# A change to a kernel

A Trainium2 kernel in raw Bass. Each change is traced through the code before it is run; then its result is given, and at the end why.

## The inputs

From the reference program:

~~~python
D_MODEL = 1024
BATCH = 1
SEQ = 512
DEPTH = 2
GRID_W = 64
CTX_LEN = 256
MIX_WIDTH = D_MODEL
F_GROUPS = 4
F_CH = MIX_WIDTH // 2 // F_GROUPS
F_WIDTH = F_GROUPS * F_CH
H_DIFF = 4
DH = MIX_WIDTH // 2 // H_DIFF // 2
DV = 2 * DH
QK_WIDTH = H_DIFF * 2 * DH
ATT_WIDTH = H_DIFF * DV
F0 = 0
Q0 = F0 + F_WIDTH
K0 = Q0 + QK_WIDTH
V0 = K0 + QK_WIDTH
G0 = V0 + ATT_WIDTH
EVEN_IN = G0 + MIX_WIDTH
CONV_WIDTH = MIX_WIDTH
CONV_K = 3
ODD_IN = 4 * CONV_WIDTH
N_EVEN = (DEPTH + 1) // 2
N_ODD = DEPTH // 2
ROPE_BASE = 10000.0
Q_BLOCK = 128
EPS = 1e-6
ATTN_SCALE = DH ** -0.5
HEAD_DIM = 64
A_HEADS = 8
A_KV = 2
B_HEADS = 8
B_KV = 2
C_HEADS = 16
D_FF = 2816
WINDOW = 128
NA_KH = 8
NA_KW = 16
ROPE_THETA = 10000.0
EVEN_IN_2 = (A_HEADS + 2 * A_KV + B_HEADS + 2 * B_KV) * HEAD_DIM
EVEN_OUT = (A_HEADS + B_HEADS) * HEAD_DIM
ODD_IN_2 = 3 * C_HEADS * HEAD_DIM
ODD_OUT = C_HEADS * HEAD_DIM
NEG_INF = -1e30
_drawn_inputs = setup_inputs
def setup_inputs(seed=0):
    out = dict(first_inputs(seed))
    for name, value in second_inputs(seed + 1).items():
        if name != "x":
            out[name + "_2"] = value
    return out
def setup_inputs(seed=0):
    import zlib
    import numpy as np
    out = dict(_drawn_inputs(seed))
    spreads = {}
    factors = {'even_q_norm': 8.0,
     'even_k_norm': 8.0,
     'even_lambda_q1': 8.0,
     'even_subln': 6.927,
     'mix_norm_2': 2.692,
     'a_q_norm_2': 8.0,
     'a_k_norm_2': 8.0,
     'b_sink_2': 64.0,
     'c_rel_bias_2': 7.107}
    for name, (base, spread) in spreads.items():
        noise = np.random.default_rng([zlib.crc32(name.encode()), seed]).standard_normal(out[name].shape)
        drawn = base * np.exp(spread * noise) if base else spread * noise
        out[name] = __import__('jax').numpy.asarray(drawn.astype(out[name].dtype))
    for name, factor in factors.items():
        out[name] = (out[name] * factor).astype(out[name].dtype)
    return out
~~~

## The kernel

This version passes the check below. Parts that the changes do not touch are left out, as marked.

~~~python
import math
from contextlib import ExitStack
import concourse.bass as bass
from concourse import mybir
import numpy as np
P = 128
F32 = mybir.dt.float32
F32R = mybir.dt.float32r
ALU = mybir.AluOpType
ACT = mybir.ActivationFunctionType
AX = mybir.AxisListType
D = 1024
TOK = 512
CTX = 256
KEYS = TOK + CTX
DH = 64
DFF = 2816
# ... lines 18 to 21 left out
KT = D // P
JT = DFF // P
GW = 8 * P
RAW = 4
# ... lines 26 to 82 left out
def in_two(ap):
    return ap.rearrange("p (a b) -> p a b", b=P)
def build(nc, wstream, vecs, lams, xt, ctxt, cmat, rope, dft, wmask, nmask, nbias, out):
    with ExitStack() as ctx:
        def sb(name, shape, dt=F32):
            return ctx.enter_context(nc.sbuf_tensor(name, shape, dt))
        def sem(name):
            return ctx.enter_context(nc.semaphore(name))
        raw = sb("raw", [P, RAW, GW])
        w_hi = sb("w_hi", [P, SPLIT, GW], F32R)
        w_lo = sb("w_lo", [P, SPLIT, GW], F32R)
        ar = sb("ar", [P, 30720], F32R)
        x = sb("x", [P, KT, TOK])
        vec = sb("vec", [P, NVEC])
        mat = sb("mat", [P, 5, P])
        rt = sb("rt", [P, 4, TOK])
        tb = sb("tb", [P, 8, TOK])
        nb = sb("nb", [P, 5, TOK])
        par = sb("par", [P, 120])
# ... lines 102 to 107 stand in the diff
        acc, sd, rstd = nb[:, 2, :], nb[:, 3, :], nb[:, 4, :]
        HALF = TOK // 2
        def area(off, a, b):
            return ar[:, off:off + a * b].rearrange("p (a b) -> p a b", a=a)
        def flat(ap):
            return ap.rearrange("p a b -> p (a b)")
# ... lines 114 to 117 left out
        FAB = [[area(22528 + 2048 * b + 1024 * s, 4, 256) for s in range(2)] for b in range(2)]
# ... lines 119 to 123 left out
        PTA = [[area(3072 * b + 1536 * s, 6, 2 * P) for s in range(2)] for b in range(2)]
        YA = [area(6144 + 4096 * s, KT, TOK) for s in range(2)]
        H = [area(4096 * s, KT, TOK) for s in range(2)]
        A_FFN = [area(8192 + JT * TOK * s, JT, TOK) for s in range(2)]
# ... lines 128 to 132 left out
        E_PT = [[area(4096 * b + 2048 * s, 4, TOK) for s in range(2)] for b in range(2)]
        Y2 = [area(22528 + 4096 * s, KT, TOK) for s in range(2)]
        O_V = ar[:, 8192:17408].rearrange("p (z k q c) -> p z k q c", z=18, k=4, q=2)
        O_Y = [[ar[:, 8192 + 1024 * hp + TOK * s:8192 + 1024 * hp + TOK * (s + 1)] for hp in range(KT)] for s in range(2)]
# ... lines 137 to 139 left out
        O_H = [area(17408 + 4096 * s, KT, TOK) for s in range(2)]
        O_P = [tb[:, :, :].rearrange("p a b -> p (a b)")[:, 3 * P * i:3 * P * (i + 1)] for i in range(10)]
        def bias_buffer(hp):
            if hp % 2:
                return nb[:, 0:2, :].rearrange("p a b -> p (a b)")[:, 0:6 * P]
# ... lines 145 to 151 left out
        def sum0(u):
            return tiny[:, 32 + u:33 + u]
        C_WIN = tb[:, 3, 0:KT * 38].rearrange("p (k c) -> p k c", k=KT)
# ... lines 155 to 161 stand in the diff
            return 2 if v < 14 else 3
        def pair_late(w):
            return [v for v in (w - 3, w - 2) if 0 <= v < 32 and v + late(v) == w]
# ... lines 165 to 182 left out
        VA_BANKS = (0, 1, 2, 4, 5, 3)
# ... lines 184 to 205 left out
        s_ld = {n: sem("loaded_" + n) for n in ("vec", "mat", "x", "ctx", "rope", "rope2", "dft", "dftc", "x2", "wmask", "lams",
# ... lines 207 to 234 left out
        at = {n: sem("attn_" + n) for n in ("s", "mx", "e", "r", "p0", "p", "t", "hi", "lo", "o", "ob", "osq", "oss",
                                            "oln", "ors", "y", "yhi", "ylo", "dg", "oad", "c")}
        bt = {n: sem("attn2_" + n) for n in ("s", "mx", "e", "sink", "r", "p", "t", "hi", "lo", "o", "yhi", "ylo")}
        ct = {n: sem("attn3_" + n) for n in ("s", "mx", "e", "p", "t", "hi", "lo", "o", "yhi", "y0", "ylo", "qk_hi", "bm", "r")}
# ... lines 239 to 245 stand in the diff
                        ("odd_in", 32), ("odd_out", 8), ("ffn0", 52), ("even2", 12), ("even2_out", 8),
                        ("ffn1", 52), ("ffn2", 52), ("odd2_v", 8), ("odd2_qk", 16), ("odd2_out", 8),
                        ("ffn3", 52)]:
            TILE0[name] = tiles
            tiles += n
        FFN_X = {"ffn0": "n2", "ffn1": "n4", "ffn2": "n5", "ffn3": "n7"}
        FFN_NEXT = {"ffn0": "n3", "ffn1": "n5", "ffn2": "n6", "ffn3": "n8"}
# ... lines 253 to 258 stand in the diff
                    return KT if what in ("hi", "lo") else 0
                if k == "n0" and what == "t":
                    return 0
                if what in ("ss", "ln", "rs"):
# ... lines 263 to 268 stand in the diff
        block = ctx.enter_context(nc.Block())
        def xtile(m):
            return x[:, m, :] if isinstance(m, int) else x[:, bass.ds(m, 1), :].rearrange("p o n -> p (o n)")
# ... lines 272 to 318 left out
        def _(pool):
            pool.memset(still[:, :], 0.0).then_inc(s_still, 1)
            pool.wait_ge(s_still, 1)
            def split(g, n, t=0, guard=True, pairs=False, after=None):
                j = n % RAW
                src, hi, lo = raw[:, j, :], weights(0, n, t), weights(1, n, t)
                if pairs:
                    src = axial(src)
                    hi, lo = (w.rearrange("p (h x c) -> p h x c", x=32, c=2) for w in (hi, lo))
# ... lines 328 to 335 left out
            def split_half(g, n, half, nth):
                j, cols = n % RAW, slice(half * TOK, (half + 1) * TOK)
# ... lines 338 to 351 left out
            def split_apart(half):
                cols = slice(half * TOK, (half + 1) * TOK)
# ... lines 354 to 376 left out
            def bias_mask(w):
                hp, j = divmod(w, 4)
# ... lines 379 to 472 left out
        def _(pe):
# ... lines 474 to 478 left out
            def group(bank, n, rhs, ready=None, t=0, kn=KT, k0=0, first=True, last=True,
                      middle=None):
# ... lines 481 to 517 left out
                    mm.then_inc(s_group, 1)
            def sum_squares_late(norm, bank=7):
                pe.wait_ge(ns["acc"], norm0(norm, "acc") + KT - 1)
# ... lines 521 to 531 stand in the diff
                    pe.wait_ge(s_ld["mat"], 16)
                    sum_squares("n0")
                if p == 5:
# ... lines 535 to 538 left out
                for c in range(4):
                    i, kk = 2 * p + c // 2, c % 2
                    k, q = 2 * (i % 4) + kk, i // 4
                    mm = pe.matmul(pb[32 * c:32 * c + 32, 0, :], C_WIN[:, k, 6 - 2 * q:38 - 2 * q],
                                   ADA0[p % 4][:, c * TOK:(c + 1) * TOK], start=(p == 0),
# ... lines 544 to 549 stand in the diff
                    pe.wait_ge(s_raw[g % RAW], ring_count(g))
                    q = i // 4
                    for kk in range(2):
# ... lines 553 to 557 left out
            def fold_rows(src, bank):
                for q in range(4):
                    mm = pe.matmul(pb[:, bank, 8 * q:8 * q + 8], src[:, q * P:(q + 1) * P], fold, start=True, stop=True)
                mm.then_inc(s_turned, 1)
# ... lines 562 to 567 stand in the diff
                group(m % 4, SPL0["gate_in"] + m, lambda b, k: HA[b][:, k, 0:TOK],
                      middle=(lambda: sum_squares("n0c", 6, CTX)) if m == 3 else None)
            def by_parity(ap):
# ... lines 571 to 583 left out
            def fourier2(g):
# ... lines 585 to 587 left out
                elif g == 0:
                    pe.wait_ge(ns["rs"], norm0("n0c", "rs") + 1)
# ... lines 590 to 676 left out
            def scores_a(u):
# ... lines 678 to 681 left out
                for i, (a, b) in enumerate(PASSES):
                    for n0, n1, bank in ((0, TOK, 4), (TOK, KEYS, 5)):
                        for m in range(2):
                            rows = slice(64 * m, 64 * m + 64)
# ... lines 686 to 789 left out
            for m in range(8):
                bank_free(TILE0["odd_out"] + m)
                group(m % 4, SPL0["odd_out"] + m, lambda b, k: YO[b][:, k, :],
                      (lambda k: pe.wait_ge(ht["ylo"], k + 1)) if m == 0 else None)
            def ffn(name):
                n0, t0, norm, i = SPL0[name], TILE0[name], FFN_X[name], FFN_NUM[name]
# ... lines 796 to 802 stand in the diff
                        group(j, n0 + j, lambda b, k: H[b][:, k, :], None, t * 4)
                with pe.Fori(0, 2) as t:
                    for m in range(4):
                        bank_free(t0 + 44 + m, t * 4)
                        for c in range(3):
                            pe.wait_ge(ft["alo"], JT * i + min(8 * c + 8, JT))
                            group(m, n0 + 44 + 3 * m + c, lambda b, k: A_FFN[b][:, k, :], None, t * 12,
                                  kn=min(8, JT - 8 * c), k0=8 * c, first=(c == 0), last=(c == 2))
# ... lines 811 to 813 left out
            def even2_tile(m):
                bank_free(TILE0["even2"] + m)
                def extras():
                    if m == 1:
                        sum_squares("n3", 5)
                    if 1 <= m <= 10:
                        qk_extra(12 + m - 1)
                group(m % 4, SPL0["even2"] + m, lambda b, k: H[b][:, k, :], h_ready("n3") if m == 0 else None,
                      middle=extras)
# ... lines 823 to 833 left out
            def scores_b(w):
# ... lines 835 to 837 left out
                elif w >= 18:
                    pe.wait_ge(bt["mx"], w - 1)
                lo, hi = (0, 4) if g == 0 else (chunks_of(j)[0], chunks_of(j)[-1] + 1)
                for q, (a, b) in enumerate(PASSES):
                    for side in range(2):
                        rows = slice(64 * side, 64 * side + 64)
# ... lines 844 to 889 left out
            for w in range(32 + 5):
# ... lines 891 to 910 left out
                if w == 34:
                    pe.wait_ge(bt["mx"], 31)
# ... lines 913 to 921 left out
            for half in range(2):
                pe.wait_ge(s_ev, TILE0["odd2_v"])
                if half == 1:
                    pe.wait_ge(ns["rs"], norm0("n6", "rs") + 1)
                    pe.wait_ge(s_rcol, 2)
                for i in range(4):
                    n = SPL0["odd2_v"] + 4 * half + i
                    arrived(n)
                    for kk in range(2):
                        k = 2 * i + kk
                        if half == 0:
                            pe.wait_ge(ns["lo"], norm0("n6x", "lo") + k + 1)
                            if k == 3:
                                sum_squares("n6")
                                pe.wait_ge(s_accp, 1)
                                for t in range(4):
                                    mm = pe.matmul(pb[:, 6, t:t + 1], accp[:, t * P:(t + 1) * P], ones[:, 0:1],
# ... lines 939 to 942 left out
                                mm = pe.matmul(pb[:, 4 * half + t, :], H[a][:, k, t * P:(t + 1) * P],
                                               W[b][:, n % SPLIT, kk * TOK:(kk + 1) * TOK],
                                               start=(k == 0 and q == 0), stop=(k == KT - 1 and q == 2))
# ... lines 946 to 960 stand in the diff
            def turn_c(w):
# ... lines 962 to 983 stand in the diff
                mm.then_inc(ct["o"], 1)
            def qk_piece(n):
                m, piece = divmod(n, 4)
                if piece == 0:
                    pe.wait_ge(s_ev, TILE0["odd2_qk"] + (m - 1 if m > 1 else -4))
                    arrived(SPL0["odd2_qk"] + m)
                    if m == 0:
                        pe.wait_ge(ns["lo"], norm0("n6", "lo") + KT)
# ... lines 992 to 997 left out
            def out_c(m, k):
                n = SPL0["odd2_out"] + m
                if k == 0:
                    if m < 2:
                        pe.wait_ge(s_ev, TILE0["odd2_qk"] + 15 + m)
                    else:
                        pe.wait_ge(ct["mx"], 64)
                    arrived(n)
                pe.wait_ge(ct["ylo"], 4 * k + 4)
# ... lines 1007 to 1037 left out
        def _(act):
# ... lines 1039 to 1130 left out
            def qk_rotate(c, bank):
                out = rotated(c)
                for i in range(4):
                    to, of = 32 * i, 32 * (i ^ 1)
# ... lines 1135 to 1185 left out
            for u in range(23):
# ... lines 1187 to 1193 left out
                if u - 1 in SUMS_AT:
                    h = SUMS_AT.index(u - 1)
                    act.wait_ge(at["oss"], h + 1)
                    act.activation(nb[:, 2, :], pb[:, 2, :], ACT.Ln, scale=1.0 / P).then_inc(at["oln"], 1)
                    act.wait_ge(at["oln"], h + 1)
                    act.activation(nb[:, 3, :], nb[:, 2, :], ACT.Exp, scale=-0.5).then_inc(at["ors"], 1)
                if u - 2 in SUMS_AT:
                    h = SUMS_AT.index(u - 2)
                    act.wait_ge(at["y"], h + 1)
                    act.activation(YA[0][:, 4 + h, :], nb[:, 4, :], ACT.Copy).then_inc(at["yhi"], 1)
# ... lines 1204 to 1207 left out
                if u < 16:
                    if u >= 2:
                        act.wait_ge(at["t"], 2 * (u - 2) + 2)
                    for m in range(2):
                        act.wait_ge(at["mx"], 2 * u + m + 1)
# ... lines 1213 to 1225 left out
                if 1 <= u < 5:
                    act.activation(YA[0][:, u - 1, :], x[:, u - 1, :], ACT.Copy).then_inc(at["yhi"], 1)
            act.wait_ge(at["ylo"], 8)
# ... lines 1229 to 1231 left out
            def next_norm(norm, m, evacuated):
                act.wait_ge(s_ev, evacuated)
                if norm == "n6":
                    gain = vcol("mix_g", 8 + m)
                    act.activation(inner(H[0][:, m, :]), inner_columns(x[:, m, :]), ACT.Copy, scale=gain)
                    act.activation(edges(H[0][:, m, :]), edge_columns(x[:, m, :]), ACT.Copy, scale=gain)\
                        .then_inc(ns["hi"], 1)
                if norm in LATER:
# ... lines 1240 to 1242 left out
                    act.activation(tile(H[0], m), xtile(m), ACT.Copy, scale=scale).then_inc(ns["hi"], 1)
            def tail(norm, tile0):
                for m in range(8):
                    next_norm(norm, m, tile0 + m + 1)
                    norm_square(norm, m, x[:, m, :])
# ... lines 1248 to 1253 stand in the diff
                    act.wait_ge(ns["t"], norm0(norm, "t") + k + 1)
                    dst, src = H[0][:, k, :], pb[:, 5 + k % 2, :] if norm == "n1" else tb[:, k % 2, :]
                    if permute:
                        dst, src = col_order(O_H[0][:, k, :]), by_column(src)
                    if permute and k == 6:
                        v_rows_hi(0)
                    if shift is None:
                        act.activation(dst, src, ACT.Copy).then_inc(ns["hi"], 1)
                    else:
                        act.activation(dst, src, ACT.Identity, bias=par[:, shift + k:shift + k + 1])\
                            .then_inc(ns["hi"], 1)
            tail("n1", TILE0["even_out"])
            hi_tiles("n1", 56)
            with act.Fori(0, 8) as t:
# ... lines 1268 to 1270 left out
                act.activation(tile(YO[0], t), tb[:, 6, :], ACT.Copy).then_inc(ht["yhi"], 1)
            act.preload_act_table_set(LN_EXP)
            tail("n2", TILE0["odd_out"])
            def ffn(name):
                t0, i, nxt = TILE0[name], FFN_NUM[name], FFN_NEXT[name]
                with act.Fori(0, JT // 2) as t:
                    for j in range(2):
                        act.wait_ge(s_ev, t * 4 + (t0 + 2 * j + 1))
                        act.activation(tb[:, 2 + j, :], tb[:, j, :], ACT.Silu).then_inc(ft["s"], 1)
                        act.wait_ge(ft["a"], t * 2 + (JT * i + j + 1))
# ... lines 1281 to 1306 left out
            def v_hi(i):
                act.wait_ge(s_vt, i + 1)
                act.wait_ge(s_zero, 2 * (i + 1))
                for side in range(2):
                    cols = slice(64 * side, 64 * side + 64)
# ... lines 1312 to 1367 left out
            def load_bias(hp):
                act.dma_start(bias_buffer(hp).rearrange("p (h c) -> p h c", h=2),
                              nbias[2 * hp:2 * hp + 2].rearrange("h p c -> p h c")).then_inc(s_nb[hp % 2], 16)
            def qk_hi(m):
                i, w = divmod(m, 2)
                if i >= 2:
                    act.wait_ge(ct["s"], 8 * (i - 1))
                act.wait_ge(s_group, SPL0["odd2_qk"] + m + 1)
                act.activation(O_QK[i % 2][w][0], pb[:, m % 2, :], ACT.Copy, scale=-SCALE if w == 0 else 1.0)\
                    .then_inc(ct["qk_hi"], 1)
# ... lines 1378 to 1381 left out
            for w in range(32 + 5):
                if w % 2 == 1 and (w + 3) // 2 < 16:
                    qk_hi((w + 3) // 2)
                if w >= 6 and w % 2 == 0:
                    half = (w - 6) // 2
                    hp, which = divmod(half, 2)
                    act.wait_ge(ct["o"], 2 * half + 2)
# ... lines 1389 to 1395 stand in the diff
                    for side in range(2):
                        p, col = O_P[2 * (v % 5) + side][:, 0:2 * P], 40 + 2 * (v % 4) + side
                        act.activation(p, p, ACT.Copy, scale=tiny[:, col:col + 1]).then_inc(ct["p"], 1)
                if 2 <= w < 34:
                    v = w - 2
                    j = v % 4
                    if v % 2 == 0 and v >= 4:
                        act.wait_ge(ct["o"], 2 * (v // 2 - 1))
                    for side in range(2):
# ... lines 1405 to 1411 stand in the diff
                    for side in range(2):
                        act.wait_ge(ct["mx"], 2 * w + side + 1)
                        p, col = O_P[2 * (w % 5) + side][:, 0:2 * P], 2 * (w % 4) + side
                        act.activation(p, p, ACT.Exp, scale=-1.0, bias=tiny[:, 8 + col:9 + col],
                                       accum_out=tiny[:, 16 + col:17 + col]).then_inc(ct["e"], 1)
                    if j == 3 and hp + 2 < 8:
                        load_bias(hp + 2)
            tail("n7", TILE0["odd2_out"])
            ffn("ffn3")
            for k in range(KT):
                act.wait_ge(ns["t"], norm0("n8", "t") + k + 1)
# ... lines 1423 to 1425 left out
        def _(dve):
# ... lines 1427 to 1431 left out
            def norm_add(norm, k, n=TOK):
                dve.wait_ge(ns["sq"], norm0(norm, "sq") + k + 1)
                if k == 0:
                    dve.tensor_copy(acc[:, 0:n], sq[0][:, 0:n]).then_inc(ns["acc"], 1)
                else:
                    dve.wait_ge(ns["acc"], norm0(norm, "acc") + k)
                    dve.tensor_tensor(acc[:, 0:n], acc[:, 0:n], sq[k % 2][:, 0:n], ALU.add)\
                        .then_inc(ns["acc"], 1)
# ... lines 1440 to 1443 left out
            dve.tensor_scalar(tiny[:, 48:56], vec[:, VEC["sink"]:VEC["sink"] + 8], -1.0, None, ALU.mult).then_inc(s_sinks, 1)
            dve.wait_ge(s_sinks, 1)
            dve.wait_ge(s_ld["x"], 16)
# ... lines 1447 to 1452 stand in the diff
            for k in range(KT):
                dve.tensor_tensor(x[:, k, :], x[:, k, :], rstd, ALU.mult).then_inc(s_xr, 1)
            dve.wait_ge(s_turned, 1)
# ... lines 1456 to 1459 left out
            def modulation(which):
                link(dve.tensor_tensor(by_chunk(par[:, 32 + 8 * which:40 + 8 * which]), both[:, which, 0:2],
                                       by_chunk(vec[:, ada_b:ada_b + 8]), ALU.add))
                link(dve.tensor_tensor(by_chunk(pb[:, 5, 64:72]), both[:, which, 2:4],
                                       by_chunk(vec[:, ada_b + 8:ada_b + 16]), ALU.add))
                dve.scalar_tensor_tensor(par[:, 16 + 8 * which:24 + 8 * which], pb[:, 5, 64:72], 1.0,
                                         vec[:, norm_g:norm_g + 8], ALU.add, ALU.mult).then_inc(s_par, 1)
                dve.wait_ge(s_par, which + 1)
            modulation(0)
            def norm_now(norm, k, src, rs, scale, t_buf):
                if k >= 2:
                    dve.wait_ge(ns["lo"], norm0(norm, "lo") + k - 1)
                dve.scalar_tensor_tensor(t_buf, src, scale, rs, ALU.mult, ALU.mult).then_inc(ns["t"], 1)
            def norm_lo(norm, k, dst_lo, dst_hi, t_buf, shift=None):
                dve.wait_ge(ns["hi"], norm0(norm, "hi") + k + 1)
                if shift is None:
                    dve.wait_ge(ns["t"], norm0(norm, "t") + k + 1)
                    dve.tensor_tensor(dst_lo, t_buf, dst_hi, ALU.subtract).then_inc(ns["lo"], 1)
                else:
                    dve.wait_ge(ns["t"], norm0(norm, "t") + k + 1)
                    dve.scalar_tensor_tensor(dst_lo, t_buf, shift, dst_hi, ALU.add, ALU.subtract)\
                        .then_inc(ns["lo"], 1)
            dve.wait_ge(s_xr, KT)
            def n0_even(k):
                if k >= 2:
                    dve.wait_ge(ns["lo"], k - 1)
                dve.tensor_scalar(pb[:, 2, :], x[:, k, :], par[:, 16 + k:17 + k], par[:, 32 + k:33 + k],
                                  ALU.mult, ALU.add).then_inc(s_even, 1)
            def n0_lo(k):
                dve.wait_ge(s_odd if k % 2 else s_even, k // 2 + 1)
                dve.wait_ge(ns["hi"], k + 1)
                dve.tensor_tensor(HA[1][:, k, 0:TOK], pb[:, 2 + k % 2, :], HA[0][:, k, 0:TOK].bitcast(F32),
                                  ALU.subtract).then_inc(ns["lo"], 1)
# ... lines 1493 to 1524 left out
            for m in range(6):
# ... lines 1526 to 1531 left out
                if 1 <= m < 5:
                    g = m - 1
                    for half in range(2):
                        dve.wait_ge(s_fab_hi, 2 * g + half + 1)
                        dst = [FAB[g % 2][s][:, 2 * half:2 * half + 2, :].rearrange("p a b -> p (a b)")
# ... lines 1537 to 1613 left out
            def v_part_lo(n):
                t = V_ORDER[n]
                bank = VA_BANKS[t]
# ... lines 1617 to 1629 left out
            def turned_lo(v, half):
                cols = slice((v % 2) * P, (v % 2) * P + P)
                dst = [PTA[v // 2 % 2][part][:, 3 * half:3 * half + 3, cols] for part in range(2)]
# ... lines 1633 to 1637 left out
            for u in range(23):
# ... lines 1639 to 1686 left out
                if 2 <= u < 6:
                    dve.wait_ge(at["yhi"], u - 1)
                    dve.tensor_tensor(YA[1][:, u - 2, :], x[:, u - 2, :], YA[0][:, u - 2, :].bitcast(F32),
                                      ALU.subtract).then_inc(at["ylo"], 1)
# ... lines 1691 to 1699 left out
            def update(norm, m, bank, scale, permute=False):
# ... lines 1701 to 1703 left out
                dve.scalar_tensor_tensor(xm, src, scale, xm, ALU.mult, ALU.add).then_inc(s_ev, 1)
            def tail(norm, seg, groups_per_tile, group0, tile0, scale, permute=False, bank0=0, banks=None):
# ... lines 1706 to 1710 left out
                for m in range(8):
# ... lines 1712 to 1715 left out
                    if norm == "n6":
                        dve.wait_ge(ns["hi"], norm0("n6x", "hi") + m + 1)
                        dve.wait_ge(s_ev, tile0 + m + 1)
                        hi, gain = H[0][:, m, :].bitcast(F32), vcol("mix_g", 8 + m)
                        dve.scalar_tensor_tensor(inner(H[1][:, m, :]), inner_columns(x[:, m, :]), gain, inner(hi),
                                                 ALU.mult, ALU.subtract)
                        for side in range(2):
                            ins = dve.scalar_tensor_tensor(edges(H[1][:, m, :])[:, side], edge_columns(x[:, m, :])[:, side],
                                                           gain, edges(hi)[:, side], ALU.mult, ALU.subtract)
                        ins.then_inc(ns["lo"], 1)
                    if norm in LATER:
                        gain, i = LATER[norm]
                        dve.wait_ge(ns["hi"], norm0(norm, "hi") + m + 1)
                        dve.wait_ge(s_ev, tile0 + m + 1)
                        dve.scalar_tensor_tensor(H[1][:, m, :], x[:, m, :], vcol(gain, i + m),
                                                 H[0][:, m, :].bitcast(F32), ALU.mult, ALU.subtract)\
                            .then_inc(ns["lo"], 1)
                    if norm == "n7" and m == KT - 2:
                        continue
                    if norm == "n7" and m == KT - 1:
# ... lines 1736 to 1741 stand in the diff
                    dve.tensor_copy(edges(accp), edge_columns(acc)).then_inc(s_accp, 1)
            def norm_tiles(norm, scale, shift=None, permute=False):
                dve.wait_ge(ns["rs"], norm0(norm, "rs") + 1)
                root, t_buf = (pb[:, 4, :], pb[:, 5:7, :]) if norm == "n1" else (rstd, tb[:, 0:2, :])
                for k in range(KT + 1):
                    if k < KT:
                        norm_now(norm, k, x[:, k, :], root, scale(k), t_buf[:, k % 2, :])
                    if k >= 1:
                        q = k - 1
                        lo, hi, t_in = H[1][:, q, :], H[0][:, q, :].bitcast(F32), t_buf[:, q % 2, :]
                        if permute:
                            lo, hi, t_in = col_order(O_H[1][:, q, :]), col_order(O_H[0][:, q, :].bitcast(F32)), \
# ... lines 1754 to 1756 left out
                        norm_lo(norm, q, lo, hi, t_in, None if shift is None else shift(q))
# ... lines 1758 to 1764 left out
            with dve.Fori(0, 8) as t:
# ... lines 1766 to 1787 left out
                dve.wait_ge(ht["yhi"], t + 1)
                dve.tensor_tensor(tile(YO[1], t), tb[:, 6, :], tile(YO[0], t).bitcast(F32), ALU.subtract)\
                    .then_inc(ht["ylo"], 1)
# ... lines 1791 to 1834 left out
            def v_lo(i):
                dve.wait_ge(s_vhi, 6 + 2 * i + 2)
                for side in range(2):
                    cols = slice(64 * side, 64 * side + 64)
# ... lines 1839 to 1847 left out
            for w in range(32 + 6):
                if 1 <= w < 17 and w != 2:
                    reciprocals(w - 1)
                if w < 32:
# ... lines 1852 to 1857 left out
                    else:
# ... lines 1859 to 1869 left out
                        dve.scalar_tensor_tensor(tiny[:, 8 + c:10 + c], tiny[:, b:b + 2], -1.0, minus_sink[:, :, i],
                                                 ALU.mult, ALU.min).then_inc(bt["mx"], 1)
# ... lines 1872 to 1879 left out
                for s in half_side(w - 1):
                    if s % 4 == 3:
                        head = s // 4
                        dve.wait_ge(bt["yhi"], head + 1)
                        dve.tensor_tensor(Y2[1][:, head, :], pb[:, 2, :], Y2[0][:, head, :].bitcast(F32),
                                          ALU.subtract).then_inc(bt["ylo"], 1)
                for v in pair_late(w):
                    j = v % 4
                    c0, cs = (0, 4) if v < 16 else (chunks_of(j)[0], len(chunks_of(j)))
                    for side in range(2):
                        n = 2 * v + side
                        dst = [E_PT[side][part][:, c0:c0 + cs, j * P:(j + 1) * P] for part in range(2)]
                        dve.wait_ge(bt["hi"], n + 1)
                        dve.tensor_tensor(dst[1], pb[:, T_BANKS[n % 3], 0:cs * P].rearrange("p (a b) -> p a b", a=cs),
                                          dst[0].bitcast(F32), ALU.subtract).then_inc(bt["lo"], 1)
# ... lines 1895 to 1897 left out
            def v_rows_lo(half):
                for t in range(4):
                    dve.wait_ge(s_vhi, 10 + 4 * half + t + 1)
                    dst = [O_V[:, 8 * half + 2:8 * half + 10, t, s, :] for s in range(2)]
                    dve.scalar_tensor_tensor(dst[1], pb[:, 4 * half + t, :].rearrange("p (z c) -> p z c", z=8),
                                             rcol[:, t:t + 1], dst[0].bitcast(F32), ALU.mult, ALU.subtract)\
# ... lines 1904 to 1906 left out
            def qk_lo(m):
                i, w = divmod(m, 2)
                dve.wait_ge(ct["qk_hi"], m + 1)
                dve.scalar_tensor_tensor(O_QK[i % 2][w][1], pb[:, m % 2, :], -SCALE if w == 0 else 1.0,
                                         O_QK[i % 2][w][0].bitcast(F32), ALU.mult, ALU.subtract)\
# ... lines 1912 to 1914 left out
            for w in range(32 + 5):
                if w % 2 == 1 and (w + 3) // 2 < 16:
                    qk_lo((w + 3) // 2)
                if w >= 6 and w % 2 == 0:
                    half = (w - 6) // 2
                    hp, which = divmod(half, 2)
                    dve.wait_ge(ct["yhi"], 2 * half + 2)
# ... lines 1922 to 1933 stand in the diff
                    n = 2 * P
                    dve.wait_ge(ct["s"], 2 * w + 2)
# ... lines 1936 to 1942 stand in the diff
                    j = v % 4
                    for side in range(2):
# ... lines 1945 to 1951 stand in the diff
                    dve.wait_ge(ct["e"], 2 * w + 2)
                    dve.reciprocal(tiny[:, 40 + c:42 + c], tiny[:, 16 + c:18 + c]).then_inc(ct["r"], 1)
            tail("n7", "odd2_out", 1, SPL0["odd2_out"], TILE0["odd2_out"], lambda m: 1.0, permute=True,
                 banks=OUT_BANKS)
            ffn("ffn3")
            dve.wait_ge(ns["rs"], norm0("n8", "rs") + 1)
# ... lines 1958 to 1960 left out
def constants():
    f = np.float32
    ident, ones = np.eye(P, dtype=f), np.ones((P, P), f)
    head = np.kron(np.eye(2, dtype=f), np.ones((DH, DH), f))
# ... lines 1965 to 1972 left out
    half = DH // 2
# ... lines 1974 to 1982 left out
    norm = 1.0 / math.sqrt(TOK * P)
# ... lines 1984 to 1999 left out
def kernel(**inputs):
# ... lines 2001 to 2042 left out
    def cols(v):
# ... lines 2044 to 2046 left out
    def rows(v):
# ... lines 2048 to 2071 left out
        args.append(nc.dram_tensor(name, v.shape, F32, kind="ExternalInput").ap())
# ... lines 2073 to 2077 left out
~~~

## The check

Each version is built for the chip and then run in the instruction-level simulator with its race detector on. The run must end, and the outputs must be finite and agree with the reference within bounds. A version can fail by a data race, a semaphore race, a deadlock, NaN or inf, wrong values, a read of memory that it has not written, or a refusal by the build. The simulator fills memory that was never written with NaN and refuses most reads of bytes that still belong to an earlier tile.

## Change 1, to the kernel above

~~~diff
--- before.py
+++ after.py
@@ -102,6 +102,7 @@
         tiny = sb("tiny", [P, 72])
         still = sb("still", [P, 4])
         c_win = sb("c_win", [P, KT, 40])
+        ones_r = sb("ones_r", [P, P], F32R)
         pb = ctx.enter_context(nc.psum_tensor("pb", [P, 8, 512], F32))
         ident, ones, bones, by_pairs, by_partners = (mat[:, i, :] for i in range(5))
         sq = [nb[:, 0, :], nb[:, 1, :]]
@@ -155,7 +156,11 @@
         S_BANKS = ((0, 1), (4, 5))
         T_BANKS = (3, 6, 7)
         C_BANKS = (4, 5)
-        CT_BANKS = (2, 3, 6)
+        def score_place(w, side):
+            return pb[:, C_BANKS[side], 2 * P * (w % 2):2 * P * (w % 2) + 2 * P]
+        def turn_place(w, side):
+            return pb[:, 2 + w % 2, 2 * P * side:2 * P * side + 2 * P]
+        VALUE_BANKS = (7, 6)
         P_ROWS = ((5, 3), (0, 1), (2, 4), (6, 7))
         SINK = 3 * P
         def late(v):
@@ -239,7 +244,8 @@
         ht = {n: sem("conv_" + n) for n in ("s", "yhi", "ylo")}
         ft = {n: sem("ffn_" + n) for n in ("s", "a", "ahi", "alo")}
         NORMS = ["n0", "n0c", "n1", "n2", "n3", "n4", "n5", "n6x", "n6", "n7", "n8"]
-        ns = {n: sem(f"norm_{n}") for n in ("sq", "acc", "ss", "ln", "rs", "t", "hi", "lo")}
+        ns = {n: sem(f"norm_{n}") for n in ("sq", "acc", "ss", "ln", "rs", "t", "hi", "lo", "ah", "al")}
+        s_ones = sem("ones_rounded")
         s_out = sem("stored")
         TILE0, tiles = {}, 0
         for name, n in [("gate_in", 8), ("fourier", 4), ("k", 4), ("q", 4), ("v", 4), ("even_out", 8),
@@ -253,6 +259,8 @@
         FFN_NUM = {"ffn0": 0, "ffn1": 1, "ffn2": 2, "ffn3": 3}
         LATER = {"n2": ("ffn1_g", 0), "n3": ("mix_g", 0), "n4": ("ffn2_g", 0), "n5": ("ffn1_g", 8), "n6x": ("mix_g", 8), "n7": ("ffn2_g", 8)}
         LAST_SQUARE = ("n1", "n8")
+        TWO_PASS = ("n2", "n4", "n5", "n7")
+        acc_parts = [A_FFN[s][:, JT - 1, :] for s in range(2)]
         def norm0(norm, what):
             def of(k):
                 if k == "n6x":
@@ -263,6 +271,8 @@
                     return 1
                 if what == "acc" and k in LAST_SQUARE:
                     return KT - 1
+                if what in ("ah", "al"):
+                    return 1 if k in TWO_PASS else 0
                 return 0 if (what == "t" and k in LATER) else KT
             return sum(of(k) for k in NORMS[:NORMS.index(norm)])
         accp, rcol = nb[:, 0, :], tiny[:, 52:56]
@@ -521,11 +531,19 @@
                 pe.matmul(pb[:, bank, :], ones, acc, start=True, stop=False)
                 pe.wait_ge(ns["sq"], norm0(norm, "sq") + KT)
                 pe.matmul(pb[:, bank, :], ones, sq[(KT - 1) % 2], start=False, stop=True).then_inc(ns["ss"], 1)
+            def sum_squares_twice(norm, bank=7):
+                pe.wait_ge(ns["ah"], norm0(norm, "ah") + 1)
+                pe.wait_ge(s_ones, 1)
+                pe.matmul(pb[:, bank, :], ones_r[:, :], acc_parts[0], start=True, stop=False)
+                pe.wait_ge(ns["al"], norm0(norm, "al") + 1)
+                pe.matmul(pb[:, bank, :], ones_r[:, :], acc_parts[1], start=False, stop=True).then_inc(ns["ss"], 1)
             def sum_squares(norm, bank=7, n=TOK):
                 pe.wait_ge(ns["acc"], norm0(norm, "acc") + KT)
                 pe.matmul(pb[:, bank, 0:n], ones, acc[:, 0:n], start=True, stop=True).then_inc(ns["ss"], 1)
             def h_ready(norm, part="lo"):
                 return lambda k: pe.wait_ge(ns[part], norm0(norm, part) + k + 1)
+            def between(n):
+                pe.matmul(pb[:, 6, 0:n], ones, flat(mat[:, 0:4, :])[:, 0:n], start=True, stop=True)
             pe.wait_ge(s_csil, 1)
             for p in range(COUNT["ada0"] // 2):
                 if p == 3:
@@ -544,6 +562,10 @@
                                    stop=(p == COUNT["ada0"] // 2 - 1))
                     if kk == 1:
                         mm.then_inc(s_ada, 1)
+                if p in (5, 6):
+                    between(TOK)
+                if p == 7:
+                    between(TOK // 2)
             def ada_pair(u):
                 for i in (2 * u, 2 * u + 1):
                     g = RAW0["ada1"] + i
@@ -562,6 +584,7 @@
             pe.wait_ge(s_row, 1)
             pe.wait_ge(s_fold, 1)
             fold_rows(tb[:, 2, :], 4)
+            between(TOK)
             side_by_side(2, TILE0["gate_in"], SPL0["gate_in"], lambda b, k: HA[b][:, k, 0:TOK], "n0", halves=True)
             for m in range(2, 8):
                 bank_free(TILE0["gate_in"] + m)
@@ -796,7 +819,7 @@
                 for j in range(4):
                     bank_free(t0 + j)
                     group(j, n0 + j, lambda b, k: H[b][:, k, :], h_ready(norm) if j == 0 else None,
-                          middle=(lambda: sum_squares(norm)) if j == 1 else None)
+                          middle=(lambda: sum_squares_twice(norm)) if j == 2 else None)
                 with pe.Fori(1, JT // 2) as t:
                     for j in range(4):
                         bank_free(t0 + j, t * 4)
@@ -946,15 +969,15 @@
                     mm.then_inc(s_group, 1)
             def scores_c(w):
                 hp, j = divmod(w, 4)
-                if w >= 1:
-                    pe.wait_ge(ct["mx"], 2 * w)
+                if w >= 2:
+                    pe.wait_ge(ct["mx"], 2 * (w - 1))
                 pe.wait_ge(s_ev, TILE0["odd2_qk"] + 2 * hp + 2)
                 first, step = NEAR[j]
                 qq, kk = O_QK[hp % 2]
                 for i, (a, b) in enumerate(PASSES):
                     for side in range(2):
                         rows = slice(64 * side, 64 * side + 64)
-                        mm = pe.matmul(in_two(pb[:, C_BANKS[side], 0:2 * P]), qq[a][rows, j * P:(j + 1) * P],
+                        mm = pe.matmul(in_two(score_place(w, side)), qq[a][rows, j * P:(j + 1) * P],
                                        blocks(kk[b][rows, :], first, step), start=(i == 0), stop=(i == 2))
                         if i == 2:
                             mm.then_inc(ct["s"], 1)
@@ -962,22 +985,22 @@
                 for side in range(2):
                     n = 2 * w + side
                     pe.wait_ge(ct["p"], n + 1)
-                    if n >= 3:
-                        pe.wait_ge(ct["lo"], n - 2)
+                    if n >= 4:
+                        pe.wait_ge(ct["lo"], n - 3)
                     for c in range(2):
                         to = 1 - c if w % 4 == 0 else c
-                        mm = pe.transpose(pb[:, CT_BANKS[n % 3], to * P:(to + 1) * P],
+                        mm = pe.transpose(turn_place(w, side)[:, to * P:(to + 1) * P],
                                           O_P[2 * (w % 5) + side][:, c * P:(c + 1) * P], ident)
                     mm.then_inc(ct["t"], 1)
             def values_c(half, side):
                 hp, which = divmod(half, 2)
                 pe.wait_ge(ct["lo"], 4 * half + 2 + side + 1)
-                if side == 0 and half >= 1:
-                    pe.wait_ge(ct["ylo"], 2 * half)
+                if side == 0 and half >= 2:
+                    pe.wait_ge(ct["ylo"], 2 * (half - 1))
                 for c, (k, q0, q1) in enumerate(NEAR_VALUES[which]):
                     o0 = 2 * P * side + (q0 - 2 * which) * P
                     for b in range(2):
-                        mm = pe.matmul(pb[:, 7, o0:o0 + (q1 - q0) * P],
+                        mm = pe.matmul(pb[:, VALUE_BANKS[half % 2], o0:o0 + (q1 - q0) * P],
                                        O_V[:, 2 * hp + 2 + side, k, :, :].rearrange("p q c -> p (q c)"),
                                        O_PT[side][b][:, k, q0 * P:q1 * P], start=(c == 0 and b == 0),
                                        stop=(c == 2 and b == 1))
@@ -1248,6 +1271,9 @@
                 if norm == "n1":
                     norm_rstd(norm, 3, dst=pb[:, 4, :])
                 elif norm != "n3":
+                    if norm in TWO_PASS:
+                        act.wait_ge(ns["acc"], norm0(norm, "acc") + KT)
+                        act.activation(acc_parts[0], acc, ACT.Copy).then_inc(ns["ah"], 1)
                     norm_rstd(norm)
             def hi_tiles(norm, shift=None, permute=False):
                 for k in range(KT):
@@ -1389,7 +1415,7 @@
                     for side in range(2):
                         rows = slice(64 * side, 64 * side + 64)
                         act.activation(O_Y[0][hp][rows, 2 * P * which:2 * P * (which + 1)],
-                                       pb[0:64, 7, 2 * P * side:2 * P * (side + 1)], ACT.Copy).then_inc(ct["yhi"], 1)
+                                       pb[0:64, VALUE_BANKS[half % 2], 2 * P * side:2 * P * (side + 1)], ACT.Copy).then_inc(ct["yhi"], 1)
                 if 1 <= w < 33:
                     v = w - 1
                     act.wait_ge(ct["r"], v + 1)
@@ -1405,7 +1431,7 @@
                         n = 2 * v + side
                         act.wait_ge(ct["t"], n + 1)
                         act.activation(O_PT[side][0][:, NEAR_CHUNKS[j], j * P:(j + 1) * P],
-                                       in_two(pb[:, CT_BANKS[n % 3], 0:2 * P]),
+                                       in_two(turn_place(v, side)),
                                        ACT.Copy).then_inc(ct["hi"], 1)
                 if w < 32:
                     hp, j = divmod(w, 4)
@@ -1447,6 +1473,7 @@
             for k in range(KT):
                 norm_add("n0", k)
             dve.wait_ge(s_ld["mat"], 16)
+            dve.tensor_copy(ones_r[:, :], ones).then_inc(s_ones, 1)
             dve.tensor_reduce(fold, ident.rearrange("p (c q) -> p q c", c=4)[:, 0:8, :], AX.X, ALU.add)\
                 .then_inc(s_fold, 1)
             dve.wait_ge(ns["rs"], 1)
@@ -1736,6 +1763,9 @@
                         norm_add(norm, KT - 2)
                     if m < KT - 1 or norm not in LAST_SQUARE:
                         norm_add(norm, m)
+                if norm in TWO_PASS:
+                    dve.wait_ge(ns["ah"], norm0(norm, "ah") + 1)
+                    dve.tensor_tensor(acc_parts[1], acc, acc_parts[0].bitcast(F32), ALU.subtract).then_inc(ns["al"], 1)
                 if norm == "n6":
                     dve.wait_ge(ns["acc"], norm0("n6", "acc") + KT)
                     dve.tensor_copy(inner(accp), inner_columns(acc))
@@ -1922,12 +1952,12 @@
                     cols = slice(2 * P * which, 2 * P * (which + 1))
                     for side in range(2):
                         rows = slice(64 * side, 64 * side + 64)
-                        dve.tensor_tensor(nb[rows, 2, 0:2 * P], pb[0:64, 7, 2 * P * side:2 * P * (side + 1)],
+                        dve.tensor_tensor(nb[rows, 2, 0:2 * P], pb[0:64, VALUE_BANKS[half % 2], 2 * P * side:2 * P * (side + 1)],
                                           O_Y[0][hp][rows, cols].bitcast(F32), ALU.subtract).then_inc(ct["y0"], 1)
                     for side in range(2):
                         rows = slice(64 * side, 64 * side + 64)
                         dve.wait_ge(ct["y0"], 2 * half + side + 1)
-                        dve.tensor_tensor(O_Y[1][hp][rows, cols], pb[64:128, 7, 2 * P * side:2 * P * (side + 1)],
+                        dve.tensor_tensor(O_Y[1][hp][rows, cols], pb[64:128, VALUE_BANKS[half % 2], 2 * P * side:2 * P * (side + 1)],
                                           nb[rows, 2, 0:2 * P], ALU.add).then_inc(ct["ylo"], 1)
                 if w < 32:
                     j, c = w % 4, 2 * (w % 4)
@@ -1936,7 +1966,7 @@
                     dve.wait_ge(ct["bm"], 2 * w + 2)
                     for side in range(2):
                         p = O_P[2 * (w % 5) + side][:, 0:n]
-                        dve.tensor_tensor_reduce(p, pb[:, C_BANKS[side], 0:n], p, 1.0, 3.0e38, ALU.add, ALU.min,
+                        dve.tensor_tensor_reduce(p, score_place(w, side), p, 1.0, 3.0e38, ALU.add, ALU.min,
                                                  tiny[:, 8 + c + side:9 + c + side]).then_inc(ct["mx"], 1)
                 if 2 <= w < 34:
                     v = w - 2
@@ -1945,7 +1975,7 @@
                         dst = [O_PT[side][part][:, NEAR_CHUNKS[j], j * P:(j + 1) * P] for part in range(2)]
                         n = 2 * v + side
                         dve.wait_ge(ct["hi"], n + 1)
-                        dve.tensor_tensor(dst[1], in_two(pb[:, CT_BANKS[n % 3], 0:2 * P]),
+                        dve.tensor_tensor(dst[1], in_two(turn_place(v, side)),
                                           dst[0].bitcast(F32), ALU.subtract).then_inc(ct["lo"], 1)
                 if w < 32:
                     c = 2 * (w % 4)
~~~

### Trace

1. The hunks, in order.
 - `ones_r`: a new SBUF tile, [128,128] F32R, 512 bytes per partition.
 - `CT_BANKS` goes. `score_place` uses half-banks of 4/5 by `w % 2`, `turn_place` uses bank `2 + w % 2` with one half per side, and `VALUE_BANKS` is (7, 6).
 - Semaphores `ah`, `al` and `s_ones` are added, with `TWO_PASS`, `acc_parts` and a `norm0` branch.
 - PE: `sum_squares_twice` and `between` are added; three `between` sites fall in the ada0 loop and one follows `fold_rows`. The ffn sum moves from j=1 to j=2.
 - PE: `scores_c`, `turn_c` and `values_c` get new places and looser waits.
 - ACT: a copy of `acc` to `acc_parts[0]`, plus new PSUM places.
 - DVE: the `ones_r` copy, the `acc_parts[1]` subtract, and new PSUM places.

2. Space. SPLIT and NVEC are in omitted lines, so no total can be formed. Growth is 512 bytes per partition.

3. Operands of the two-pass sum. `ones_r` is written once by `dve.tensor_copy(ones_r[:, :], ones)` after the `mat` wait, and PE waits for `s_ones` >= 1. `acc_parts` are F32R slices of `ar`, so both matmul operands are F32R. The ACT copy and DVE subtract write SBUF. All are legal, and the bytes are written before they are read.

4. Do `acc_parts` overwrite live data? `A_FFN[0]` tile 21 is 8192+10752 = 18944..19456; `A_FFN[1]` tile 21 is 30208..30720. The second lies inside `Y2[1]` (26624..30720), and the first inside `O_H[0]` (17408..21504). ACT writes only after `ns["acc"]` reaches norm0+KT, so every x tile of the preceding projection has been updated and its groups are finished. For n5 the same holds for the last reads of `A_FFN`. The later overwrite of tile 21 by ffn comes from groups that PE issues after the sum, with matmuls completing in program order. Closed.

5. Counts. For n2, n4, n5 and n7, `norm0(.., "ah")` gives 0, 1, 2, 3; n6x returns 0 through its own branch. ACT increments `ah` once per tail, DVE waits for it and increments `al` once, and PE waits for each. The signature with `groups_per_tile`, and the n6 and n8 cases inside `tail`, fit ffn calling it for n5; the calls themselves are in omitted lines.

6. Could j=2 deadlock? PE needs groups 0 and 1 and the first half of group 2, in banks 0, 1, 2, before bank 7 is summed. Those need earlier evacuations and the H parts, and those `lo` writes precede the DVE subtract. ACT emits `ah` before it waits for the root in `norm_rstd`. No cycle appears in the printed lines.

7. `between`: bank 6, fp32 `ones` by 512 (or 256) columns of `mat`. PE waited for `s_ld["mat"]` at p==3, before p=5. `sum_squares("n0c", 6, CTX)` comes later on PE with start=True. ACT reads bank 6 only after that sum signals. Closed for the printed lines.

8. Value banks. Half 2 waits for `ylo` >= 2, so half 0 has left bank 7; half 3 waits for 4, so half 1 has left bank 6; half 15 waits for 28, so half 13 is done. The readers take `VALUE_BANKS[half % 2]`, and ACT waits for `o` >= 2*half+2, both sides. Whether `out_c` touches bank 6 near the end depends on `OUT_BANKS`, which is in omitted lines.

9. Byte reuse of scores. At w=2, `mx` >= 2: tile 0 has left half 0. At w=17, `mx` >= 32: tile 15 has left half 1. At w=31, `mx` >= 60: tile 29 has left. Bytes never overlap. Turns: n=4 needs `lo` >= 1, n=63 needs `lo` >= 60; the same place is used by n-4. Bytes are safe too.

10. Are banks safe? Take w=5. PE waits for `mx` >= 8, meaning tiles 0 to 3 were reduced. It then writes `pb[:, 4, 256:512]` and `pb[:, 5, 256:512]`. Tile 4 was announced by `s` = 10; DVE, at `wait_ge(ct["s"], 2 * w + 2)`, reads `pb[:, 4, 0:256]` and then `pb[:, 5, 0:256]` over all 128 partitions. Does anything order PE's writes for tile 5 after that read? The removed wait, `mx` >= 2*w = 10, did. The remaining wait is satisfied before DVE starts tile 4, and the `s_ev` wait concerns qk evacuation per head pair (tiles 4 to 7 share one value). So a TensorE write and a VectorE read can be in bank 4 at once, in the same quadrants.

11. The Trainium skill's page on PSUM says that two engines on one bank and quadrant at once raise a collision even at disjoint columns, with wrong data read, and that guarding must be by bank and quadrant rather than by address. Disjoint halves therefore do not close step 10.

12. Same question for turns. At v=4, side 0 has n=8 and side 1 has n=9, both in bank 2. PE transposes n=8 and increments `t` to 9; ACT may then read `pb[:, 2, 0:256]`. PE's n=9 waits only for `p` >= 10 and `lo` >= 6, neither of which depends on ACT's n=8 read. So PE writes columns 256..512 of bank 2 while ACT reads columns 0..256. Next, after `hi` >= 9, DVE reads side 0 while ACT reads side 1 of the same bank, again unordered. Formerly n % 3 put neighbouring n in different banks.

13. Does an accumulation start harm the neighbour's data? `start=True` clears bits over the bank, but the neighbouring half holds a finished group, whose data stays. No wrong sum arises from that alone.

14. Weighing. The norm and filler changes close on semaphores and offsets; the value double-buffer closes by bank. The score and turn places order bytes but not banks, on nearly every tile of the last attention. A detector that tracks banks should meet unordered accesses by PE with DVE, and by PE with ACT, in banks 4/5 and 2/3; one that tracks bytes alone would find nothing. The forecast is a PSUM bank conflict, held with moderate confidence.

Verdict before the run: it fails with a data race (chance of passing: 42 in 100).

### Result

The version failed with a data race.

~~~text
PsumBankConflict: PSUM bank conflict (core 0): DVE READ(pb) and the earlier PE WRITE(pb) both use PSUM bank 4, partitions 0-31, and nothing orders them: the earlier instruction is PE instruction #8858 and engine DVE is only synchronized with PE instructions through #8841.
Prior Instruction I-7987 :  PE Matmult out=[dt.float32@pb_set+2304:[[4096, 128], [1, 256]]] in=[dt.float32r@ar_set+1088:[[30720, 64], [1, 256]], dt.float32r@ar_set+640:[[30720, 64], [1, 128]]] start_tensor_calc=False stop_tensor_calc=True tile_size=(64, 128) tile_position=(0, 0)  update:S[attn3_s]++1
Current Instruction I-13657 : DVE TENSOR_TENSOR_REDUCE_ADD_MIN wait:S[attn3_bm]>=2 out=[dt.float32@tb_set:[[4096, 128], [1, 256]], dt.float32@tiny_set+8:[[72, 128], [1, 1]]] in=[dt.float32@pb_set+2048:[[4096, 128], [1, 256]], dt.float32@tb_set:[[4096, 128], [1, 256]], 300000000000000000000000000000000000000, 1] isa_opcode=174 verify=True op_name=TENSOR_TENSOR_REDUCE_ADD_MIN rd1_en=True subdim=0 shape=CustomDveShape.TTSS imm2=0.0 row=3 perf_max=0 stateful=False 
~~~

## Trying a fix

Step 10 found this: bank 4, with PE writing `pb_set+2304` (`score_place` half 1) and DVE reading `pb_set+2048` under `attn3_bm` >= 2, so tiles 1 and 0. The loosened `mx` wait must return. Step 12's slip in `turn_place` needs one bank per side and a matching `lo` wait.

~~~diff
--- before.py
+++ after.py
@@ -160,5 +160,5 @@
             return pb[:, C_BANKS[side], 2 * P * (w % 2):2 * P * (w % 2) + 2 * P]
         def turn_place(w, side):
-            return pb[:, 2 + w % 2, 2 * P * side:2 * P * side + 2 * P]
+            return pb[:, 2 + side, 2 * P * (w % 2):2 * P * (w % 2) + 2 * P]
         VALUE_BANKS = (7, 6)
         P_ROWS = ((5, 3), (0, 1), (2, 4), (6, 7))
@@ -970,6 +970,6 @@
             def scores_c(w):
                 hp, j = divmod(w, 4)
-                if w >= 2:
-                    pe.wait_ge(ct["mx"], 2 * (w - 1))
+                if w >= 1:
+                    pe.wait_ge(ct["mx"], 2 * w)
                 pe.wait_ge(s_ev, TILE0["odd2_qk"] + 2 * hp + 2)
                 first, step = NEAR[j]
@@ -986,6 +986,6 @@
                     n = 2 * w + side
                     pe.wait_ge(ct["p"], n + 1)
-                    if n >= 4:
-                        pe.wait_ge(ct["lo"], n - 3)
+                    if n >= 2:
+                        pe.wait_ge(ct["lo"], n - 1)
                     for c in range(2):
                         to = 1 - c if w % 4 == 0 else c
~~~

Scores of tile w now follow both reductions of tile w-1. Turn n follows the `lo` of turn n-2, the last reader of its bank, while ACT and DVE work on neighbouring turns in different banks. Side 1 of the original already waited for `lo` >= 2*w - 1, so a deadlock looks unlikely. The main risk is bank 6, now used by values, against `OUT_BANKS` and other omitted lines. Chance of passing: 84 in 100.

The patched version failed with a data race.

~~~text
RaceCondition: Single-core race (core 0)
WRITE(nb) without proper synchronization with prior op READ(nb) which is DVE instruction #1346, but this WRITE is only synchronized with DVE instructions through #1345.
Prior Instruction I-14108 : DVE TensorTensor wait:S[attn3_y0]>=29 out=[dt.float32r@ar_set+15872:[[30720, 64], [1, 256]]] in=[dt.float32@pb_set+265728:[[4096, 64], [1, 256]], dt.float32@nb_set+1024:[[2560, 64], [1, 256]]] op=AluOpType.add  update:S[attn3_ylo]++1
Current Instruction I-14112 : DVE TensorTensor wait:S[attn3_yhi]>=32 out=[dt.float32@nb_set+1024:[[2560, 64], [1, 256]]] in=[dt.float32@pb_set+3072:[[4096, 64], [1, 256]], dt.float32@ar_set+15616:[[30720, 64], [1, 256]]] op=AluOpType.subtract  update:S[attn3_y0]++1
~~~

### A second try, on top of the first

The score conflict is gone, and a fault that it hid now shows. The current instruction waits `attn3_yhi` >= 32, so it is half 15's first subtract, writing `nb[rows, 2, 0:2 * P]`. The prior one waits `attn3_y0` >= 29, so it is half 14's side 0 add, still reading those bytes at `nb_set+1024`. Formerly `values_c(15, 0)` waited for `ylo` >= 30, and `o` and `yhi` carried that order to DVE. Change 1 lowered it to 28, which frees bank 7 but not the scratch, still single. For earlier halves, later score and turn work likely supplied the order. With the scratch left single, the repair has to order each half's subtracts after the previous half's two adds, `ylo` >= 2 * half. A wait on DVE does that and keeps the two value banks; restoring the PE wait would undo them.

~~~diff
--- before.py
+++ after.py
@@ -1950,4 +1950,6 @@
                     hp, which = divmod(half, 2)
                     dve.wait_ge(ct["yhi"], 2 * half + 2)
+                    if half >= 1:
+                        dve.wait_ge(ct["ylo"], 2 * half)
                     cols = slice(2 * P * which, 2 * P * (which + 1))
                     for side in range(2):
~~~

Each half adds two to `ylo`, so half 15 waits for 30, which both adds of half 14 supply. They precede the wait in DVE program order and need nothing from PE after it, so no deadlock arises. `O_Y` columns differ by half. What remains is the unseen end: `OUT_BANKS` against bank 6, and the last tail and ffn3. Chance of passing: 85 in 100.

The patched version passed the check.

The run confirms the three repairs together; the turn hunk was never tested alone, and nothing was run on a chip. The patch cures the faults. It gives up the score overlap between tiles, so the halves in `score_place` now serve nothing. Turn n now waits for the `lo` of turn n-2, where the kernel before the change waited only for that of turn n-3, so the halves in `turn_place` serve nothing either. Side 0 of both the score and `ylo` waits is held for side 1 too, more than it needs. In the second try, "frees bank 7" is false: half 15 uses bank 6.

## Why change 1 failed

A guard on PSUM must go by bank and quadrant, as the trace drew from the Trainium skill's PSUM page. Before the change, `if w >= 1: pe.wait_ge(ct["mx"], 2 * w)` protected the scores. A chip would be harmed whenever PE's write and DVE's read of bank 4 overlap in time (not run). The second rule: a wait that frees one buffer may also guard a scratch that stays single, here `nb[rows, 2, 0:2 * P]`, once covered by `ylo` >= 2 * half.

The trace in hindsight. The forecast was right, by the right cause. Step 10 decided it, with w=5; the run met the same pair four tiles earlier, at w=1 against w=0, where no `mx` wait stands at all.

Step 1 is false in "three `between` sites fall in the ada0 loop": two call sites are printed there, making three calls, for p 5, 6 and 7.

The result settles step 14's doubt: the detector tracks banks, not only bytes. Step 12's fault in the turn places was reported by no run; the patched version gives each side its own bank.

Step 8 holds for the banks, but step 14 closed the value double-buffer by bank alone and missed the scratch in `nb` that the loosened `ylo` wait had also guarded. The second run showed it. That race is over the same bytes of `nb`, in a part that the first patch left as it was, so step 14's "one that tracks bytes alone would find nothing" is false for change 1 as a whole.

Steps 2, 5 and 8 rested partly on left-out lines.

To carry over. When a change double-buffers PSUM by halves of one bank and loosens the wait by one tile, check that the writer of the new half is still ordered after the other engine's read of the old half, because the guard must be by bank and quadrant. Then check what else the old wait ordered, such as a scratch that is still single.
